# A change to a kernel

A Trainium2 kernel in raw Bass. Each change is traced through the code before it is run; then its result is given, and at the end why.

## The inputs

From the reference program:

~~~python
D_MODEL = 1024
BATCH = 1
SEQ = 256
DEPTH = 4
N_MIXERS = 3
N_A = (DEPTH + 2) // 3
N_B = (DEPTH + 1) // 3
N_C = DEPTH // 3
BLOCK = 128
N_META = 16
PAD = BLOCK - N_META
NEG = -1e30
DEEPNORM_ALPHA = (2.0 * DEPTH) ** 0.25
DEEPNORM_BETA = (8.0 * DEPTH) ** -0.25
LN_EPS = 1e-5
RMS_EPS = 1e-6
FOX_HEADS = 16
FOX_HEAD_DIM = 64
FOX_GATE_BIAS = 4.0
SWA_Q_HEADS = 16
SWA_KV_HEADS = 2
SWA_HEAD_DIM = 64
WINDOW = 128
ROPE_THETA = 500000.0
ROPE_DIM = SWA_HEAD_DIM // 4
MLA_HEADS = 16
MLA_Q_LORA = 384
MLA_KV_LORA = 256
MLA_NOPE = 64
MLA_ROPE = 32
MLA_V = 64
MLA_ROPE_THETA = 10000.0
D_FF = 2816
CONV_W = 3
kernel_name = "hybrid_fox_swa_mla_convffn_trunk"
~~~

The reference program's inputs, by name, type and shape:

~~~text
x: float32 [1, 256, 1024]
meta_tokens: float32 [16, 1024]
ln1_g: float32 [4, 1024]
ln1_b: float32 [4, 1024]
ln2_g: float32 [4, 1024]
ln2_b: float32 [4, 1024]
fox_w_in: float32 [2, 1024, 3088]
fox_b_f: float32 [2, 16]
fox_w_o: float32 [2, 1024, 1024]
swa_w_in: float32 [1, 1024, 1280]
swa_sinks: float32 [1, 16]
swa_w_o: float32 [1, 1024, 1024]
mla_w_a: float32 [1, 1024, 672]
mla_g_q: float32 [1, 384]
mla_g_kv: float32 [1, 256]
mla_w_uq: float32 [1, 384, 1536]
mla_w_ukv: float32 [1, 256, 2048]
mla_w_o: float32 [1, 1024, 1024]
ffn_w_in: float32 [4, 1024, 5632]
ffn_conv_w: float32 [4, 3, 5632]
ffn_conv_b: float32 [4, 5632]
ffn_w_out: float32 [4, 2816, 1024]
~~~

## The kernel

This version passes the check below. Parts that the changes do not touch are left out, as marked.

~~~python
from contextlib import ExitStack
import numpy as np
import concourse.bass as bass
from concourse import mybir
F32 = mybir.dt.float32
F32R = mybir.dt.float32r
ALU = mybir.AluOpType
ACT = mybir.ActivationFunctionType
P = 128
D = 1024
DC = D // P
SEQ = 256
N_META = 16
T = SEQ + N_META
DEPTH = 4
ALPHA = (2.0 * DEPTH) ** 0.25
LN_EPS = 1e-5
RMS_EPS = 1e-6
NEG = -1e30
HEADS = 16
HD = 64
ROPE_DIM = HD // 4
WINDOW = 128
Q_LORA, KV_LORA, MLA_ROPE = 384, 256, 32
D_FF = 2816
FC = D_FF // P
FA = 13
SPLIT = (FA + 1) // 2
LAT = 8
UNIT = 8 * P
RING = 4
CENTER_DVE = 6
CENTER_FIRST = 3
AHEAD = RING - 1
BANKS = 4
O_LEAD, O_LED = 2, 6
X_PARTS = 2
ROW = 288
PAIRS = HEADS // 2
ROPED0 = 1 + PAIRS + 1
CHUNKS = ((0, N_META), (N_META, N_META + P), (N_META + P, T))
TAIL = T - 2 * P
SCOL = ((P + TAIL, P + 2 * TAIL), (0, P + TAIL), (P + 2 * TAIL, P + 2 * TAIL + T))
SW = SCOL[2][1]
KCOL = ((TAIL, 2 * TAIL), (TAIL, P + 2 * TAIL), (0, T))
TURNED = (0, P + 3 * TAIL, 2 * P + 3 * TAIL, P)
PT1, PT2, PTW = T, T + P, T + P + 3 * TAIL
KINDS = tuple(("fox", "swa", "mla")[i % 3] for i in range(DEPTH))
SCALE = {"fox": HD ** -0.5, "swa": HD ** -0.5, "mla": (HD + MLA_ROPE) ** -0.5}
class Stage:
    def __init__(self, name, panels, units, body=None, banks=BANKS, shift=0):
        self.name, self.panels, self.units, self.banks, self.shift = name, panels, units, banks, shift
        self.body = body or len(panels)
        self.turns = len(panels) // self.body
        self.body_units = units // max(1, self.turns)
    def new_units(self, j):
        before = {u for p in self.panels[:j] for u, _, _ in p}
        return sorted({u for u, _, _ in self.panels[j]} - before)
def whole(name, n, body=None, banks=BANKS, shift=0):
    return Stage(name, [[(j, k, k) for k in range(DC)] for j in range(n)], n, body, banks, shift)
QT, KT = Q_LORA // P, KV_LORA // P
ROPE_PANELS = 4
def rope_head(name):
    return Stage(name, [[(0, r * QT + k, k) for k in range(QT)] for r in range(2)], 1, banks=2)
def latent_pairs(name):
    sizes = [QT, QT, KT, QT] + [QT, KT] * (PAIRS - 1)
    first = [sum(sizes[:j]) for j in range(len(sizes))]
    panels = [[((f + k) // DC, (f + k) % DC, k) for k in range(n)] for f, n in zip(first, sizes)]
    return Stage(name, panels, -(-sum(sizes) // DC), banks=2)
DOWN_TILES = (8, 7, 7)
def down(name):
    one = [(u, t, sum(DOWN_TILES[:u]) + t) for u in range(3) for t in range(DOWN_TILES[u])]
    return Stage(name, [[(3 * j + u, t, k) for u, t, k in one] for j in range(DC)], 3 * DC, 4)
MIXER = {
    "fox": [whole("v", 8, 4), whole("qk", 16, banks=2), whole("o", 8, 4)],
    "swa": [whole("vk", 2), whole("q", 8, banks=2), whole("o", 8, 4, shift=2)],
    "mla": [whole("a", 6), rope_head("r"), Stage("vt", [], 2, body=1), latent_pairs("qk"), whole("o", 8, 4)],
}
FFN = [whole("up", 2 * FC, 4), down("down")]
def plan():
    u = p = 0
    layers = []
    for kind in KINDS:
        stages = {}
        for s in MIXER[kind] + FFN:
            stages[s.name] = (s, u, p)
            u += s.units
            p += len(s.panels)
        layers.append(stages)
    return layers, u, p
LAYERS, N_UNITS, _ = plan()
NEXT = [s for a, kind in enumerate(KINDS) for s in
        ("up", MIXER[KINDS[a + 1]][0].name if a + 1 < DEPTH else None)]
LAST_FROM = {"o": N_META - 2, "up": N_META - 2, "down": N_META}
WARM = 20
TABLES = "natural_log_exp_and_others"
ROPES = [sum({"fox": 0, "swa": 1 + 8, "mla": 1 + 4}[k] for k in KINDS[:a + 1]) for a in range(DEPTH)]
def const_columns():
    at, n = {}, 0
    for name, width in (
        ("ident", P), ("ones", P), ("perm_swa", P), ("perm_mla", P),
        ("mask_causal", SW), ("mask_window", SW),
        ("cos_swa", T), ("sin_swa", T), ("cos_mla", T), ("sin_mla", T),
        ("ln", DEPTH * 2 * 2 * DC), ("conv", DEPTH * 2 * FC * 4), ("sinks", HEADS),
        ("gate_b", 2), ("gate_w", 2 * DC * 16), ("rms_g", 5), ("pick", HEADS),
    ):
        at[name] = (n, n + width)
        n += width
    return at, n
CONST, N_CONST = const_columns()
INITS = 8
def build_program(nc, x, weights, consts, out):
    with ExitStack() as ctx:
        def sb(name, shape, dt=F32):
            return ctx.enter_context(nc.sbuf_tensor(name, shape, dt))
        def sem(name):
            return ctx.enter_context(nc.semaphore(name))
        h_all = sb("h", [P, DC + 2, T])
        h, squares = h_all[:, 0:DC], h_all[:, DC:DC + 2]
        h_hi = sb("h_hi", [P, DC, ROW], F32R)[:, :, 0:T]
        h_lo = sb("h_lo", [P, DC, ROW], F32R)[:, :, 0:T]
        hid_hi = sb("hid_hi", [P, FA, ROW], F32R)[:, :, 0:T]
        hid_lo = sb("hid_lo", [P, FA, ROW], F32R)[:, :, 0:T]
        with nc.sbuf_tensor("keys", [P, HEADS, T], F32) as keys:
            pass
        hid2 = sb("hid2", [P, 2, FC - FA, ROW], F32R)[:, :, :, 0:T]
        queries = sb("queries", [P, HEADS, T])
        q_rope = sb("q_rope", [P, 4, T])
        v_tok = sb("v_tok", [P, 3, D])
        raw = [sb(f"raw{s}", [P, UNIT]) for s in range(RING)]
# ... lines 131 to 139 left out
        probs_t = sb("probs_t", [P, 2, PTW])
# ... lines 141 to 151 left out
        ps = ctx.enter_context(nc.psum_tensor("ps", [P, 8, 512], F32))
        def c(name, rows=P):
            a, b = CONST[name]
            return cst[0:rows, a:b]
# ... lines 156 to 188 left out
        class Own:
# ... lines 190 to 201 left out
            def mark(self, ins):
                ins.then_inc(self.s, 1)
                self.k += 1
                return self.i * self.per + (self.off + self.k) if self.looping else self.base + self.k
            def link(self, ins):
                self.eng.wait_ge(self.s, self.mark(ins))
        def bank(p, n=BANKS):
# ... lines 209 to 219 left out
        def turns(eng, n, emit, first=0):
            if n - first == 1:
                emit(first)
            elif n > first:
# ... lines 224 to 227 left out
        def _(sp):
            sp.dma_start(raw[0][:], weights[0]).then_inc(raw_landed[0], 16)
            for n in range(X_PARTS):
                part = slice(n * DC // X_PARTS, (n + 1) * DC // X_PARTS)
# ... lines 232 to 235 left out
            def unit(u, s):
                sp.wait_ge(lo_ready, u - (RING - 1))
                src = weights[u] if isinstance(u, int) else weights[bass.ds(u, 1)].rearrange("a p n -> p (a n)")
                sp.dma_start(raw[s][:], src).then_inc(raw_landed[s], 16)
# ... lines 240 to 245 left out
            for chunk in range(DC):
                sp.wait_ge(out_ready, chunk + 1)
                sp.dma_start(out[chunk], h[:, chunk, N_META:T]).then_inc(out_stored, 16)
            sp.wait_ge(out_stored, 16 * DC)
        @block.tensor
        def _(pe):
            def panel(s, u0, p0, i, j, rhs, ready, t0, freed=None, k0=0):
# ... lines 253 to 256 left out
                elif not (isinstance(pn, int) and pn < s.banks):
# ... lines 258 to 260 left out
                for n, (u, t, k) in enumerate(tiles):
# ... lines 262 to 288 left out
                        whi, wlo = w_hi[slot][:, k * P:(k + 1) * P], w_lo[slot][:, k * P:(k + 1) * P]
                        xhi, xlo = (x_part[:, t0:T] for x_part in rhs(k))
                        m = pe.matmul(b, whi, xhi, start=k == 0, stop=False)
                        if (k == 0 and j == 0 and u0) or (k == DC - 1 and j):
                            m.then_inc(w_used, 1)
                        pe.matmul(b, whi, xlo, start=False, stop=False)
                        m = pe.matmul(b, wlo, xhi, start=False, stop=k == DC - 1)
                        if k == DC - 1:
                            m.then_inc(panel_done, 1)
            def leading_from_h(n, s, u0, p0, count, t0):
                slots = [(u0 + j) % RING for j in range(count)]
                banks = [bank(p0 + j + s.shift)[:, t0:T] for j in range(count)]
                for k in range(DC - 1):
                    at_k = slice(k * P, (k + 1) * P)
                    pe.wait_ge(norm_hi, 8 * n + k + 1)
                    for j, (b, slot) in enumerate(zip(banks, slots)):
                        if k == 0:
                            if p0 + j >= BANKS:
                                pe.wait_ge(bank_free, p0 if s.shift else p0 + j - (BANKS - 1))
                            pe.wait_ge(lo_ready, u0 + j + 1)
                        m = pe.matmul(b, w_hi[slot][:, at_k], h_hi[:, k, t0:T], start=k == 0, stop=False)
                        if k == 0 and j == 0 and u0:
                            m.then_inc(w_used, 1)
                        pe.matmul(b, w_lo[slot][:, at_k], h_hi[:, k, t0:T], start=False, stop=False)
                    pe.wait_ge(h_ready, 8 * n + k + 1)
                    for b, slot in zip(banks, slots):
                        pe.matmul(b, w_hi[slot][:, at_k], h_lo[:, k, t0:T], start=False, stop=False)
                at_k = slice((DC - 1) * P, DC * P)
                pe.wait_ge(h_ready, 8 * n + DC)
                for j, (b, slot) in enumerate(zip(banks, slots)):
                    m = pe.matmul(b, w_hi[slot][:, at_k], h_hi[:, DC - 1, t0:T], start=False, stop=False)
                    if j:
                        m.then_inc(w_used, 1)
                    pe.matmul(b, w_hi[slot][:, at_k], h_lo[:, DC - 1, t0:T], start=False, stop=False)
                    pe.matmul(b, w_lo[slot][:, at_k], h_hi[:, DC - 1, t0:T],
                              start=False, stop=True).then_inc(panel_done, 1)
            def gemm(layer, name, rhs, ready=None, after=None, lead=0, straight=False, led=0):
                s, u0, p0 = LAYERS[layer][name]
                t0 = LAST_FROM.get(name, 0) if layer == DEPTH - 1 else 0
                def turn(i):
                    for j in range(s.body):
                        if isinstance(i, int) and i == 0 and j < lead:
                            if j == 0 and name in ("o", "down"):
                                leading_panels(s, u0, p0, rhs, ready, lead, t0, range(led, DC))
                            elif j == 0:
                                leading_from_h(2 * layer + (name == "up"), s, u0, p0, lead, t0)
                        else:
                            panel(s, u0, p0, i, j, rhs, ready, t0, None, O_LED if name == "o" and i == 0 and j == O_LEAD else 0)
                        if after is not None:
                            after(i, j)
                if straight:
                    for i in range(s.turns):
                        turn(i)
                elif lead:
                    turn(0)
                    turns(pe, s.turns, turn, first=1)
                else:
                    turns(pe, s.turns, turn)
            def from_h(k):
                return h_hi[:, k, :], h_lo[:, k, :]
            def from_first(k):
                return hid_hi[:, k, :], hid_lo[:, k, :]
            def from_latent(first):
                return lambda k: (hid_hi[:, LAT + first + k, :], hid_lo[:, LAT + first + k, :])
            def from_hidden(k):
                return hidden(0, k), hidden(1, k)
            def norm_ready(n):
                return lambda k: pe.wait_ge(h_ready, 8 * n + k + 1)
            n_v = [0]
            def turn_value(m, where):
                b = ps[:, where]
                for ch in (2, 0, 1):
                    a, e = ch * P, min(T, (ch + 1) * P)
                    t = pe.transpose(b[0:e - a, ch * P:(ch + 1) * P], v_t(m)[:, a:e], ident)
                t.then_inc(v_turned, 1)
            def score_latent(a, m):
                if m:
                    pe.wait_ge(masked, HEADS * a + 2 * m)
                for ch, (lo, hi) in enumerate(CHUNKS):
                    hi_q = max(hi, P)
                    for s in range(2):
                        r = slice(HD * s, HD * s + HD)
                        pe.matmul(ps[0:hi_q - lo, 2 + s, slice(*SCOL[ch])], queries[r, m, lo:hi_q],
                                  keys[r, m, slice(*KCOL[ch])], start=True, stop=False)
                    for s in range(2):
                        t = MLA_ROPE * ((2 * m + s) % 4)
                        r = slice(t, t + MLA_ROPE)
                        ins = pe.matmul(ps[0:hi_q - lo, 2 + s, slice(*SCOL[ch])],
                                        queries[r, PAIRS + m // 2, lo:hi_q], keys[r, PAIRS, slice(*KCOL[ch])],
                                        start=False, stop=True)
                ins.then_inc(scored, 2)
            def score_pair(a, kind, m):
                if m:
                    pe.wait_ge(masked, HEADS * a + 2 * m)
                fox = kind == "fox"
                if fox:
                    for s in range(2):
                        hn = 2 * m + s
                        r = slice(HD * s, HD * s + HD)
                        pe.matmul(ps[:, 2 + s, 0:SW], pick[r, hn:hn + 1].broadcast_to([HD, P]),
                                  dec[r], start=True, stop=False)
                for ch, (lo, hi) in enumerate(CHUNKS):
                    hi_q = max(hi, P)
                    for s in range(2):
                        r = HD * s
                        ins = pe.matmul(ps[0:hi_q - lo, 2 + s, slice(*SCOL[ch])], queries[r:r + HD, m, lo:hi_q],
                                        keys[r:r + HD, m if fox else m // 4, slice(*KCOL[ch])],
                                        start=not fox, stop=not fox or ch == 2)
                ins.then_inc(scored, 2)
            def turn(a, hn):
                h0 = HEADS * a
                pe.wait_ge(normed, h0 + hn + 1)
                if hn >= 2:
                    pe.wait_ge(pt_copied, h0 + hn - 1)
                b, pr = ps[:, 4 + hn % 2], probs[:, hn % 4]
                for n, col in enumerate(TURNED):
                    t = pe.transpose(b[:, n * P:(n + 1) * P], pr[:, col:col + P], ident)
                t.then_inc(transposed, 1)
            def mix(a, kind, m):
                pe.wait_ge(pt_copied, HEADS * a + 2 * m + 2)
                pe.wait_ge(o_split, PAIRS * a + m)
                if m == 0:
                    pe.wait_ge(v_corners, 32 * (a + 1))
                for t in range(3):
                    for s in range(2):
                        hn = 2 * m + s
                        col = (hn // 8 if kind == "swa" else hn) * HD
                        o, pt = ps[HD * s:HD * s + HD, 6], probs_t[:, s]
                        if t < 2:
                            dst, src = o[:, (0, N_META + P)[t]:T], pt[:, (0, PT1)[t]:(PT1, PT2)[t]]
                        else:
                            dst = o[:, 0:3 * P].rearrange("p (g c) -> p g c", g=3)[:, :, 0:TAIL]
                            src = pt[:, PT2:PTW].rearrange("p (g c) -> p g c", g=3)
                        ins = pe.matmul(dst, v_tok[:, t, col:col + HD], src, start=t == 0, stop=t == 2)
                ins.then_inc(mixed, 1)
            def output(n, stage, rhs, ready=None, after=None, lead=0, led=0):
                p0 = LAYERS[n // 2][stage][2]
                gemm(n // 2, stage, rhs, ready, after, lead=lead, straight=True, led=led)
                pe.wait_ge(sums_added, 6 * (n + 1))
                pe.matmul(ps[:, 5, 0:T], ones, totals[:, 0, :], start=True, stop=False)
                pe.matmul(ps[:, 6, 0:T], ones, totals[:, 1, :], start=True, stop=False)
                pe.wait_ge(bank_free, p0 + 8)
                pe.matmul(ps[:, 5, 0:T], ones, h[:, 7, :], start=False, stop=True).then_inc(mean_done, 1)
                pe.wait_ge(squared, 8 * n + 8)
                pe.matmul(ps[:, 6, 0:T], ones, squares[:, 1, :], start=False, stop=True).then_inc(sq_mean_done, 1)
                if n < 2 * DEPTH - 1:
                    slot = LAYERS[(n + 1) // 2][NEXT[n]][1] % RING
                    pe.wait_ge(hi_ready, LAYERS[(n + 1) // 2][NEXT[n]][1] + 1)
                    with pe.Fori(0, WARM // 4):
                        for _ in range(4):
                            pe.matmul(ps[:, 7, 0:T], w_hi[slot][:, 0:P], w_hi[slot][:, P:P + T], start=True, stop=True)
            def third_panel(a, ks):
                s, u0, p0 = LAYERS[a]["o"]
                t0 = LAST_FROM["o"] if a == DEPTH - 1 else 0
                b, slot = bank(p0 + O_LEAD + s.shift)[:, t0:T], (u0 + O_LEAD) % RING
                pe.wait_ge(masked, HEADS * (a + 1))
                pe.wait_ge(lo_ready, u0 + O_LEAD + 1)
                for k in ks:
                    whi, wlo = (w[slot][:, k * P:(k + 1) * P] for w in (w_hi, w_lo))
                    xhi, xlo = (x_part[:, t0:T] for x_part in from_first(k))
                    pe.matmul(b, whi, xhi, start=k == 0, stop=False)
                    pe.matmul(b, whi, xlo, start=False, stop=False)
                    pe.matmul(b, wlo, xhi, start=False, stop=False)
            def o_ready(a, kind, k):
                if k == 0:
                    pe.wait_ge(bank_free, LAYERS[a]["o"][2])
                if k == O_LED and kind != "mla":
                    turn(a, HEADS - 2)
                    turn(a, HEADS - 1)
                if k == O_LED:
                    third_panel(a, range(0, 3))
                if k == DC - 1:
                    mix(a, kind, PAIRS - 1)
                    third_panel(a, range(3, O_LED))
                pe.wait_ge(o_split, PAIRS * a + k + 1)
            def lead_o(a, kind, ks):
                s, u0, p0 = LAYERS[a]["o"]
                t0 = LAST_FROM["o"] if a == DEPTH - 1 else 0
                leading_panels(s, u0, p0, from_first, lambda k: o_ready(a, kind, k), O_LEAD, t0, ks)
            n_swap = [0]
            n_fox = 0
            for a, kind in enumerate(KINDS):
                nr = norm_ready(2 * a)
                if kind == "fox":
                    pv, (sq, uq, pq) = LAYERS[a]["v"][2], LAYERS[a]["qk"]
                    def value(m):
                        pe.wait_ge(bank_free, pv + m + 1)
                        if m >= 2:
                            pe.wait_ge(v_copied, n_v[0] + m - 1)
                        turn_value(m, 4 + m % 2)
                    def after_v(i, j):
                        m = i * 4 + j
                        if m == 1 and a == 0:
                            pe.wait_ge(const_landed, 16)
                        if m >= 3:
                            value(m - 3)
                        if m == 2:
                            pe.wait_ge(gate_split, 1)
                            for k in range(DC):
                                ghi, glo = (g[:, n_fox, k, :] for g in gate_parts)
                                out_ = ps[0:16, 6, 0:T]
                                pe.matmul(out_, ghi, h_hi[:, k, :], start=k == 0, stop=False)
                                pe.matmul(out_, ghi, h_lo[:, k, :], start=False, stop=False)
                                g = pe.matmul(out_, glo, h_hi[:, k, :], start=False, stop=k == DC - 1)
                            g.then_inc(gate_done, 1)
                    gemm(a, "v", from_h, nr, after=after_v, lead=3 if a else 1)
                    def pair_panel(j):
                        if j % 2 == 0 and j >= 2:
                            pe.wait_ge(taken, PAIRS * n_fox + j // 2)
                        panel(sq, uq, pq, 0, j, from_h, None, 0, pq + j - 3 if j < 2 else None)
                    for m in range(PAIRS + 1):
                        if m == 1:
                            pe.wait_ge(decay_done, n_fox + 1)
                        if m:
                            pe.wait_ge(taken, PAIRS * n_fox + m)
                            pe.wait_ge(bank_free, pq + 2 * m)
                            score_pair(a, kind, m - 1)
# ... lines 506 to 526 left out
                elif kind == "swa":
# ... lines 528 to 532 left out
                    def swap(src, done, where=7):
# ... lines 534 to 536 left out
                        pe.matmul(ps[:, where, 0:T], perm, src, start=True, stop=True).then_inc(swapped, 1)
# ... lines 538 to 562 left out
                else:
# ... lines 564 to 569 left out
                    def sum_squares(ks):
# ... lines 571 to 575 left out
                        for n, (lo, hi) in enumerate(cols):
                            for k in ks:
                                ins = pe.matmul(ps[0:hi - lo, 5 if is_q else 4, n:n + 1], y[:, k % 4, lo:hi],
                                                ones[:, 0:1], start=k == ks[0], stop=k == ks[-1])
                        ins.then_inc(lat_sum, len(ks))
                    def swap(src):
                        pe.wait_ge(roped, n_swap[0])
                        pe.matmul(ps[:, 7, 0:T], perm, src, start=True, stop=True).then_inc(swapped, 1)
# ... lines 584 to 592 left out
                    def value_panel(n):
                        chunk, half = n // 2, n % 2
                        lo, hi = chunk * P, min(T, (chunk + 1) * P)
                        if n >= 2:
                            pe.wait_ge(vt_copied, n - 1)
                        out_ = ps[0:hi - lo, 2 + n % 2]
                        for k in range(KT):
# ... lines 600 to 603 left out
                            xhi, xlo = (x[:, LAT + QT + k, lo:hi] for x in (hid_hi, hid_lo))
# ... lines 605 to 620 left out
                    for n, (lo, hi) in enumerate(((0, P), (P, 2 * P), (2 * P, T))):
                        ins = pe.matmul(ps[:, 6, lo:hi], lat_col[0:hi - lo, 1, n:n + 1].broadcast_to([hi - lo, P]),
                                        ident[0:hi - lo, 0:hi - lo], start=True, stop=True)
                    ins.then_inc(lat_spread, 1)
# ... lines 625 to 647 left out
                        if m in (1, 4):
                            swap_rope(2 + m // 4)
                        if m >= 2:
                            turn(a, 2 * m - 4)
                            turn(a, 2 * m - 3)
                        if 3 <= m < PAIRS:
                            mix(a, kind, m - 3)
                    lead_o(a, kind, range(5, O_LED))
                    turn(a, HEADS - 2)
                    turn(a, HEADS - 1)
                    mix(a, kind, PAIRS - 2)
                def after_o(i, j):
                    if i * 4 + j == O_LEAD - 1:
                        pe.wait_ge(masked, HEADS * (a + 1))
                output(2 * a, "o", from_first, lambda k: o_ready(a, kind, k), after_o, O_LEAD, O_LED)
                gemm(a, "up", from_h, norm_ready(2 * a + 1), lead=3)
                output(2 * a + 1, "down", from_hidden, lambda k: pe.wait_ge(hid_ready, FC * a + k + 1))
        @block.scalar
        def _(act):
            own = Own(act, act_own)
            def split_hi(u):
                u, slot, rounds = u
                act.wait_ge(raw_landed[slot], rounds * 16)
                if not (isinstance(u, int) and u < RING):
                    act.wait_ge(w_used, u - (RING - 1))
                act.activation(w_hi[slot][:], raw[slot][:], ACT.Copy).then_inc(hi_ready, 1)
            def units_of(layer, name, i, j):
                s, u0, _ = LAYERS[layer][name]
                for u in s.new_units(j):
                    first = u0 + u + AHEAD
                    if isinstance(i, int) and i * s.body_units + first >= N_UNITS:
                        continue
                    yield (i * s.body_units + first, first % RING,
                           i * (s.body_units // RING) + (first // RING + 1)
                           if s.turns > 1 else first // RING + 1)
            def gemm(layer, name, evac=None, links=0, straight=False):
                s, _, p0 = LAYERS[layer][name]
                def turn(i):
                    own.turn(i, links)
                    for j in range(s.body):
                        for u in units_of(layer, name, i, j):
                            split_hi(u)
                        if evac is not None:
                            evac(i, j, i * s.body + (p0 + j))
                if straight:
                    for i in range(s.turns):
                        turn(i)
                else:
                    turns(act, s.turns, turn)
                own.turned(s.turns)
            n_v = [0]
            def copy_value(m, where):
                act.wait_ge(v_turned, n_v[0] + m + 1)
                b = ps[:, where]
                act.activation(v_tok[32:48, 2, m * P:(m + 1) * P], b[0:16, 2 * P:3 * P], ACT.Copy)
                act.activation(v_tok[:, 0:2, m * P:(m + 1) * P],
                               b[:, 0:2 * P].rearrange("p (c n) -> p c n", c=2), ACT.Copy).then_inc(v_copied, 1)
            def corner_values(cols):
                for n, chunk in enumerate((1, 0)):
                    act.dma_start(v_tok[TAIL * n:TAIL * n + TAIL, 2, 0:cols],
                                  v_tok[0:TAIL, chunk, 0:cols]).then_inc(v_corners, 16)
            def exps(a, kind, hn):
                h0, s = HEADS * a, hn % 2
                act.wait_ge(masked, h0 + hn + 1)
                if hn >= 4:
                    act.wait_ge(transposed, h0 + hn - 3)
                if kind == "swa":
                    a0, _ = CONST["sinks"]
                    act.activation(sink_exp[:, s, :], stats[:, s, 0, :], ACT.Exp, bias=cst[:, a0 + hn:a0 + hn + 1])
                for ch, (lo, hi) in enumerate(CHUNKS):
                    r = hi - lo
                    ins = act.activation(probs[0:r, hn % 4, slice(*SCOL[ch])],
                                         scores[0:r, s, slice(*SCOL[ch])], ACT.Exp, scale=-1.0,
                                         bias=stats[0:r, s, 0, ch:ch + 1],
                                         accum_out=stats[0:r, s, 1, ch:ch + 1])
                ins.then_inc(exped, 1)
            def copy_turned(a, hn):
                s = hn % 2
                act.wait_ge(transposed, HEADS * a + hn + 1)
                if hn >= 2:
                    act.wait_ge(mixed, PAIRS * a + hn // 2)
                b = ps[:, 4 + s]
                act.activation(probs_t[:, s, N_META:PT2], b[:, 0:3 * P], ACT.Copy)
                act.activation(probs_t[0:32, s, PT2:PT2 + 2 * TAIL].rearrange("p (g c) -> p g c", g=2),
                               b[0:32, 3 * P:4 * P].rearrange("p (g c) -> p g c", c=TAIL)[:, 0:8:7, :], ACT.Copy)
                act.activation(probs_t[32:48, s, PT2 + 2 * TAIL:PTW], b[32:48, 4 * P - TAIL:4 * P],
                               ACT.Copy).then_inc(pt_copied, 1)
            def out_hi(a, m):
                act.wait_ge(mixed, PAIRS * a + m + 1)
                act.activation(hid_hi[:, m, :], ps[:, 6, 0:T], ACT.Copy).then_inc(o_hi, 1)
            def split_panel(a, name, j):
                for u in units_of(a, name, 0, j):
                    split_hi(u)
            def square(n, k):
                p0 = LAYERS[n // 2]["down" if n % 2 else "o"][2]
                act.wait_ge(bank_free, p0 + k + 1)
                if k >= 2:
                    act.wait_ge(sums_added, 6 * n + max(1, k - 2))
                elif n and k == 1:
                    act.wait_ge(sq_mean_done, n)
                act.activation(squares[:, k % 2, :], h[:, k, :], ACT.Square).then_inc(squared, 1)
            def output(n, stage):
                def after(i, j, pn):
                    k = i * 4 + j
                    if k == 1 and n % 2:
                        act.preload_act_table_set(TABLES)
                    if k:
                        square(n, k - 1)
                gemm(n // 2, stage, after, straight=True)
                square(n, 7)
                act.wait_ge(mean_done, n + 1)
                act.activation(mean_sq, ps[:, 5, 0:T], ACT.Square).then_inc(mean_squared, 1)
                act.activation(mean, ps[:, 5, 0:T], ACT.Copy).then_inc(mean_copied, 1)
                act.wait_ge(var_done, n + 1)
                own.link(act.activation(rstd[:], rstd[:], ACT.Ln, bias=eps[:, 0:1]))
                act.activation(rstd[:], rstd[:], ACT.Exp, scale=-0.5).then_inc(std_done, 1)
                last = n == 2 * DEPTH - 1
                for k in range(DC):
                    act.wait_ge(rescaled, 8 * n + k + 1)
                    beta = ln_par[:, n, 1, k:k + 1]
                    if last:
                        act.activation(h[:, k, :], h[:, k, :], ACT.Identity, bias=beta).then_inc(out_ready, 1)
                    else:
                        act.activation(h_hi[:, k, :], h[:, k, :], ACT.Identity, bias=beta).then_inc(norm_hi, 1)
            def affine(n, ks):
                for k in ks:
                    act.wait_ge(h_ready, 8 * (n + 1) + k + 1)
                    act.activation(h[:, k, :], h[:, k, :], ACT.Identity,
                                   bias=ln_par[:, n, 1, k:k + 1]).then_inc(affine_done, 1)
            act.preload_act_table_set(TABLES)
            split_hi((0, 0, 1))
            for k in range(DC):
                if k % (DC // X_PARTS) == 0:
                    act.wait_ge(x_landed[k * X_PARTS // DC], 16)
                act.activation(h_hi[:, k, :], h[:, k, :], ACT.Copy).then_inc(norm_hi, 1)
            for u in range(1, AHEAD):
                split_hi((u, u, 1))
            n_fox = 0
            for a, kind in enumerate(KINDS):
                if kind == "fox":
                    pq = LAYERS[a]["qk"][2]
                    def gate_act_ops():
                        z, mag, e, u1, lnu = (y[0:16, 0, :], y[0:16, 1, :], y[0:16, 2, :], y[0:16, 3, :],
                                              gated[0:16, :])
                        act.wait_ge(gate_done, n_fox + 1)
                        gb = CONST["gate_b"][0] + n_fox
                        bias = cst[0:16, gb:gb + 1]
                        act.activation(z, ps[0:16, 6, 0:T], ACT.Identity, bias=bias)
                        own.link(act.activation(mag, ps[0:16, 6, 0:T], ACT.Abs, bias=bias))
                        own.link(act.activation(e, mag, ACT.Exp, scale=-1.0))
                        own.link(act.activation(u1, e, ACT.Identity, bias=1.0))
                        act.activation(lnu, u1, ACT.Ln).then_inc(gate_act, 1)
                    for m in range(PAIRS):
                        split_panel(a, "v", m)
                        if a and m == 0:
                            affine(2 * a - 1, range(DC))
                        if m == 1 and a == 0:
                            act.wait_ge(const_landed, 16)
                            act.wait_ge(init_done, INITS)
                            act.activation(gate_hi[:], c("gate_w"), ACT.Copy).then_inc(gate_hi_done, 1)
                        if m >= 3:
                            copy_value(m - 3, 4 + (m - 3) % 2)
                        if m == 3:
                            gate_act_ops()
                    def take_q(m):
                        act.wait_ge(panel_done, pq + 2 * m + 1)
                        act.activation(queries[:, m, :], bank(pq + 2 * m, 2), ACT.Copy,
                                       scale=SCALE["fox"]).then_inc(taken, 1)
                    for m in range(PAIRS + 1):
# ... lines 817 to 841 left out
                elif kind == "swa":
# ... lines 843 to 863 left out
                else:
# ... lines 865 to 873 left out
                    def latent_root(dst, src, n):
                        over = (SCALE["mla"] ** -2, 1.0)[n]
                        rows = dst.shape[0]
                        return act.activation(dst, src, ACT.Sqrt, scale=float(D) / (Q_LORA, KV_LORA)[n] * over,
                                              bias=eps[0:rows, (3, 1)[n]:(4, 2)[n]])
# ... lines 879 to 894 left out
                    def take_r(r):
# ... lines 896 to 900 left out
                        act.activation(y[:, 2 + r % 2, :], bank(p, 2), ACT.Copy).then_inc(bank_free, 1)
                    def copy_vt(n):
                        chunk, half = n // 2, n % 2
                        rows = min(T, (chunk + 1) * P) - chunk * P
# ... lines 905 to 907 left out
                        r0 = 32 if chunk == 2 else 0
                        act.activation(v_tok[r0:r0 + rows, chunk, half * 512:half * 512 + 512], ps[0:rows, 2 + n % 2],
                                       ACT.Copy, scale=lat_col[0:rows, 1, chunk:chunk + 1]).then_inc(vt_copied, 1)
                    def take_q(m):
                        p = pq + 2 + 2 * m if m else pq + 1
                        act.wait_ge(panel_done, p + 1)
                        act.activation(queries[:, m, :], bank(p, 2), ACT.Copy).then_inc(q_taken, 1)
# ... lines 915 to 917 left out
                    act.activation(squares[:, 1, :], ps[:, 6, 0:T], ACT.Copy).then_inc(lat_std, 1)
# ... lines 919 to 960 left out
                def hidden_hi(k, dst):
                    act.wait_ge(gate_mul, k + 1)
                    act.activation(dst, gated[:], ACT.Copy).then_inc(hid_hi_done, 1)
                def up_turn(least):
                    def turn(i):
                        for j in range(4):
# ... lines 967 to 978 left out
                            col = (lambda w: par[:, idx, w:w + 1]) if isinstance(idx, int) else \
                                (lambda w: par[:, bass.ds(idx, 1), w])
                            act.wait_ge(panel_done, i * 4 + (pu + j + 1))
                            act.activation(y[:, j, :], bank(pu + j), ACT.Identity,
                                           scale=col(2), bias=col(3)).then_inc(conv_begun, 1)
# ... lines 984 to 991 left out
        def _(pool):
# ... lines 993 to 997 left out
            for buf, value in ((stats[:], 1.0), (v_tok[:, 2], 0.0), (probs_t[:], 0.0), (probs[:], 0.0)):
# ... lines 999 to 1006 left out
            for a, kind in enumerate(KINDS):
                norm(2 * a, "o")
                pu = LAYERS[a]["up"][2]
                def gate(k, slot, hi, lo):
# ... lines 1011 to 1017 left out
                    pool.tensor_tensor(lo, gated[:], hi.bitcast(F32), ALU.subtract).then_inc(hid_ready, 1)
# ... lines 1019 to 1031 left out
        def _(dve):
# ... lines 1033 to 1074 left out
            def rope(qn, swap_no, cos, sin, dst, rows=P, where=7):
                tt(y[0:rows, 0, :], qn[0:rows], cos[0:rows], ALU.mult)
                dve.wait_ge(swapped, swap_no)
                own.link(tt(y[0:rows, 1, :], ps[0:rows, where, 0:T], sin[0:rows], ALU.mult))
                return tt(dst, y[0:rows, 0, :], y[0:rows, 1, :], ALU.add)
            def mask_scores(a, kind, hn):
# ... lines 1081 to 1083 left out
                for ch, (lo, hi) in enumerate(CHUNKS):
                    r, cols = hi - lo, slice(*SCOL[ch])
                    ins = dve.tensor_tensor_reduce(
                        out=scores[0:r, s, cols], in0=ps[0:r, 2 + s, cols],
                        in1=mask[0:r, cols], scale=q_scale[0:r, ch:ch + 1] if kind == "mla" else -1.0,
                        scalar=neg_sinks[0:r, hn:hn + 1] if kind == "swa" else 3.0e38, op0=ALU.add, op1=ALU.min,
                        accum_out=stats[0:r, s, 0, ch:ch + 1])
                ins.then_inc(masked, 1)
            def normalise(a, kind, hn):
# ... lines 1093 to 1099 left out
                for ch, (lo, hi) in enumerate(CHUNKS):
                    pr = probs[0:hi - lo, hn % 4, slice(*SCOL[ch])]
                    ins = dve.tensor_scalar(pr, pr, rinv[0:hi - lo, s, ch:ch + 1], None, ALU.mult)
                ins.then_inc(normed, 1)
# ... lines 1104 to 1106 left out
            def output(n, stage):
                def with_square(i):
                    return h_all[:, i:DC + i % 2 + 1:DC + i % 2 - i]
                def add_sums(k):
# ... lines 1111 to 1113 left out
                    elif n:
# ... lines 1115 to 1165 left out
            for a, kind in enumerate(KINDS):
                if kind == "fox":
# ... lines 1168 to 1185 left out
                    def decay_rows():
# ... lines 1187 to 1189 left out
                        row, keys0 = both[:, 0:SW], SCOL[2][0] + TAIL
                        total = both[:, keys0:keys0 + T]
                        own.link(dve.tensor_tensor_scan(total, zero, lnu, 0.0, ALU.mult, ALU.add))
                        copy(row[:, slice(*SCOL[0])], total[:, 0:CHUNKS[0][1]])
                        copy(row[:, SCOL[2][0]:keys0], total[:, 2 * P:T])
                        own.link(copy(row[:, slice(*SCOL[1])], total[:, 0:CHUNKS[1][1]]))
                        copy(dec[HD:HD + 16], row)
# ... lines 1197 to 1223 left out
                    def take_k(m):
                        dve.wait_ge(panel_done, pq + 2 * m + 2)
                        b = bank(pq + 2 * m + 1, 2)
                        copy(keys[:, m, 0:TAIL], b[:, 2 * P:T])
                        copy(keys[:, m, TAIL:T], b[:, 0:2 * P]).then_inc(bank_free, 2)
# ... lines 1229 to 1245 left out
                elif kind == "swa":
# ... lines 1247 to 1260 left out
                    def rope_keys():
                        own.link(rope(q_rope[:, 0, :], base, cos, sin, q_rope[:, 0, :], where=6))
                        for g in range(2):
                            for r in range(2):
                                src = q_rope[64 * g:64 * g + 64, 0, :]
                                copy(keys[64 * r:64 * r + 64, g, 0:TAIL], src[:, 2 * P:T])
                                ins = copy(keys[64 * r:64 * r + 64, g, TAIL:T], src[:, 0:2 * P])
                        ins.then_inc(roped, 1)
# ... lines 1269 to 1293 left out
                else:
# ... lines 1295 to 1316 left out
                    def rope_key_rows():
# ... lines 1318 to 1323 left out
                        tt(keys[:, PAIRS, 0:TAIL], one[:, 2 * P:T], two[:, 2 * P:T], ALU.add)
                        tt(keys[:, PAIRS, TAIL:T], one[:, 0:2 * P], two[:, 0:2 * P],
# ... lines 1326 to 1334 left out
                    def take_k(m):
# ... lines 1336 to 1338 left out
                        tt(keys[:, m, 0:TAIL], b[:, 2 * P:T], kv_rstd[:, 2 * P:T], ALU.mult)
                        tt(keys[:, m, TAIL:T], b[:, 0:2 * P], kv_rstd[:, 0:2 * P], ALU.mult).then_inc(bank_free, 2)
# ... lines 1341 to 1378 left out
                def conv(i, j, b, pn):
                    idx = i * 4 + j
                    par = conv_par[:, a]
                    col = (lambda w: par[:, idx, w:w + 1]) if isinstance(idx, int) else \
# ... lines 1383 to 1385 left out
                    own.link(dve.scalar_tensor_tensor(yj[:, 1:T], b[:, 0:T - 1], col(1), yj[:, 1:T],
                                                      ALU.mult, ALU.add))
                    dve.scalar_tensor_tensor(yj[:, 2:T], b[:, 0:T - 2], col(0), yj[:, 2:T],
# ... lines 1389 to 1401 left out
def down_units(w):
# ... lines 1403 to 1405 left out
    for u, n in enumerate(DOWN_TILES):
# ... lines 1407 to 1409 left out
def layer_units(a, kind, inp):
# ... lines 1411 to 1415 left out
    elif kind == "swa":
        w = inp["swa_w_in"][j]
        kd = 2 * HD
        mixer = [units(m) for m in (w[:, D + kd:], w[:, D:D + kd], w[:, :D], inp["swa_w_o"][j])]
    else:
# ... lines 1421 to 1425 left out
        uq = inp["mla_w_uq"][j].reshape(Q_LORA, HEADS, HD + MLA_ROPE)
        ukv = inp["mla_w_ukv"][j].reshape(KV_LORA, HEADS, 2 * HD)
        rope = panels(uq[:, :, HD:].reshape(Q_LORA, HEADS * MLA_ROPE))
        queries, keys = panels(uq[:, :, :HD].reshape(Q_LORA, D)), panels(ukv[:, :, :HD].reshape(KV_LORA, D))
        tiles = [rope[2][:, k] for k in range(QT)]
        for m in range(PAIRS):
            tiles += [queries[m][:, k] for k in range(QT)] + [keys[m][:, k] for k in range(KT)]
# ... lines 1433 to 1436 left out
        values = np.ascontiguousarray(ukv[:, :, HD:].reshape(KT, P, D))
        mixer = [units(wide), units(uq[:, :, HD:].reshape(Q_LORA, HEADS * MLA_ROPE), 2)[:1], values, qk,
# ... lines 1439 to 1455 left out
def masks():
    both = []
    for window in (T, WINDOW):
        m = np.full((P, SW), NEG, np.float32)
        for ch, (lo, hi) in enumerate(CHUNKS):
            q, k = np.arange(lo, hi)[:, None], np.arange(hi)[None, :]
            seen = (k <= q) & ((q - k < window) | (k < N_META))
            seen = np.roll(seen, TAIL, 1) if ch == 2 else seen
            m[:hi - lo, slice(*SCOL[ch])] = np.where(seen, 0.0, NEG)
        both.append(m)
    return both
def const_block(inp):
    block = np.zeros((P, N_CONST), np.float32)
    def put(name, a, rows=P):
        lo, hi = CONST[name]
        block[:rows, lo:hi] = a.reshape(rows, hi - lo)
    put("ident", np.eye(P, dtype=np.float32))
    put("ones", np.full((P, P), 1.0 / D, np.float32))
    for name, args in (("swa", (ROPE_DIM, 500000.0, HD)), ("mla", (MLA_ROPE, 10000.0, MLA_ROPE))):
# ... lines 1475 to 1495 left out
def kernel(**inputs):
# ... lines 1497 to 1500 left out
    arrays = {
        "in_x": np.ascontiguousarray(tokens.T.reshape(DC, P, T)),
        "in_weights": np.concatenate([u for a, kind in enumerate(KINDS) for u in layer_units(a, kind, inp)], 0),
# ... lines 1504 to 1513 left out
~~~

## The check

Each version is built for the chip and then run in the instruction-level simulator with its race detector on. The run must end, and the outputs must be finite and agree with the reference within bounds. A version can fail by a data race, a semaphore race, a deadlock, NaN or inf, wrong values, a read of memory that it has not written, or a refusal by the build. The simulator fills memory that was never written with NaN and refuses most reads of bytes that still belong to an earlier tile. The race detector takes semaphore waits and drains, with what follows from them, as order. Queue order serves between TensorE's matmuls and transposes, except in the row-tile case below; on another engine it does not order a compute instruction's write after an earlier compute instruction's read, whatever the distance. It also counts as data races, when nothing orders them, two engines on one PSUM bank and 32-partition quadrant, reads included; two matmuls from different row tiles of one tiling mode into one bank and quadrant; and two Pool instructions in which different Q7 cores both read or both write the same 16 partitions, the cores being counted from each operand's start partition. A wait on an engine's compute instruction covers its earlier compute instructions. Most reads of SBUF or PSUM bytes last written under another tensor's name are refused, padding included.

## Change 1, to the kernel above

~~~diff
--- before.py
+++ after.py
@@ -44,7 +44,7 @@
 SW = SCOL[2][1]
 KCOL = ((TAIL, 2 * TAIL), (TAIL, P + 2 * TAIL), (0, T))
 TURNED = (0, P + 3 * TAIL, 2 * P + 3 * TAIL, P)
-PT1, PT2, PTW = T, T + P, T + P + 3 * TAIL
+PT1, PT2, PTW = T, T + P, T + P + 2 * TAIL
 KINDS = tuple(("fox", "swa", "mla")[i % 3] for i in range(DEPTH))
 SCALE = {"fox": HD ** -0.5, "swa": HD ** -0.5, "mla": (HD + MLA_ROPE) ** -0.5}
 class Stage:
@@ -409,17 +409,22 @@
                 pe.wait_ge(o_split, PAIRS * a + m)
                 if m == 0:
                     pe.wait_ge(v_corners, 32 * (a + 1))
-                for t in range(3):
+                for t in range(4):
                     for s in range(2):
                         hn = 2 * m + s
                         col = (hn // 8 if kind == "swa" else hn) * HD
                         o, pt = ps[HD * s:HD * s + HD, 6], probs_t[:, s]
+                        rows, chunk = slice(0, P), min(t, 2)
                         if t < 2:
                             dst, src = o[:, (0, N_META + P)[t]:T], pt[:, (0, PT1)[t]:(PT1, PT2)[t]]
+                        elif t == 2:
+                            rows = slice(0, 2 * TAIL)
+                            dst = o[:, 0:2 * P].rearrange("p (g c) -> p g c", g=2)[:, :, 0:TAIL]
+                            src = pt[rows, PT2:PTW].rearrange("p (g c) -> p g c", g=2)
                         else:
-                            dst = o[:, 0:3 * P].rearrange("p (g c) -> p g c", g=3)[:, :, 0:TAIL]
-                            src = pt[:, PT2:PTW].rearrange("p (g c) -> p g c", g=3)
-                        ins = pe.matmul(dst, v_tok[:, t, col:col + HD], src, start=t == 0, stop=t == 2)
+                            rows = slice(2 * TAIL, 3 * TAIL)
+                            dst, src = o[:, 2 * P:T], pt[rows, PTW - TAIL:PTW]
+                        ins = pe.matmul(dst, v_tok[rows, chunk, col:col + HD], src, start=t == 0, stop=t == 3)
                 ins.then_inc(mixed, 1)
             def output(n, stage, rhs, ready=None, after=None, lead=0, led=0):
                 p0 = LAYERS[n // 2][stage][2]
@@ -728,9 +733,8 @@
                     act.wait_ge(mixed, PAIRS * a + hn // 2)
                 b = ps[:, 4 + s]
                 act.activation(probs_t[:, s, N_META:PT2], b[:, 0:3 * P], ACT.Copy)
-                act.activation(probs_t[0:32, s, PT2:PT2 + 2 * TAIL].rearrange("p (g c) -> p g c", g=2),
-                               b[0:32, 3 * P:4 * P].rearrange("p (g c) -> p g c", c=TAIL)[:, 0:8:7, :], ACT.Copy)
-                act.activation(probs_t[32:48, s, PT2 + 2 * TAIL:PTW], b[32:48, 4 * P - TAIL:4 * P],
+                act.activation(probs_t[0:48, s, PT2:PTW].rearrange("p (g c) -> p g c", g=2),
+                               b[0:48, 3 * P:4 * P].rearrange("p (g c) -> p g c", c=TAIL)[:, 0:8:7, :],
                                ACT.Copy).then_inc(pt_copied, 1)
             def out_hi(a, m):
                 act.wait_ge(mixed, PAIRS * a + m + 1)
~~~

### Trace

1. The diff, hunk by hunk.
 - Constants: `PTW` falls from `T + P + 3 * TAIL` to `T + P + 2 * TAIL`. It sets the width of `probs_t`, shape `[P, 2, PTW]`.
 - `mix` on TensorE: the loop grows from three to four values of `t`. `t == 2` now reads rows 0:32 and writes two column groups. The new `t == 3` reads rows 32:48 and writes one. Output is bank 6; operands are `v_tok` and `probs_t`; `mixed` is incremented by the last matmul.
 - `copy_turned` on ScalarE: two copies out of bank `4 + s` become one over partitions 0:48 into `probs_t[0:48, s, PT2:PTW]`. It carries `pt_copied`.

2. Numbers. P = 128, T = 272, TAIL = 16. `CHUNKS` = (0,16), (16,144), (144,272). `SCOL` = (144,160), (0,144), (160,432), and `TURNED` = (0, 176, 304, 128). PT1 = 272, PT2 = 400, and PTW goes from 448 to 432. The tile shrinks by 16 fp32 per slot, so space is not at risk.

3. What does the fourth transposed block hold? It turns columns 128:256 of `probs`.
 - Partitions 0:16 are keys 128..143 for queries 16..143.
 - Partitions 16:32 are keys 0..15 for chunk 0, with queries 0..15 in the first 16 columns.
 - Partitions 32:48 are the tail keys 256..271 for queries 144..271.

 The slice `[:, 0:8:7, :]` with c = 16 takes groups 0 and 7, columns 384:400 and 496:512 of the bank.

4. Does the merged copy put these where the matmuls look?
 - Columns 400:416 get group 0 and 416:432 get group 7.
 - On partitions 0:16, group 0 is queries 16..31 against keys 128..143, causally masked. Group 7 is queries 128..143.
 - On partitions 16:32, group 0 is queries 0..15. Group 7 is rows 112..127 of chunk 0's columns, which chunk 0 (16 rows) never writes; the Pool loop names `(probs[:], 0.0)` for them.
 - On partitions 32:48, group 7 is 144 + 112..127, queries 256..271, as the old third group had.

 The values are in place.

5. Is the copy legal? Input and output are `[48, 2, 16]` fp32, both starting at partition 0, PSUM to SBUF on ScalarE. The newly read group 0 on partitions 32:48 was written by the same transpose `b[:, n * P:(n + 1) * P]`, over all 128 partitions. The wait `act.wait_ge(transposed, HEADS * a + hn + 1)` covers it. The write over `probs_t` from the previous pair waits on `act.wait_ge(mixed, PAIRS * a + hn // 2)`. For hn = 2 that is 8a + 1, the count after mix m = 0. `pt_copied` still rises once per head.

6. Does the arithmetic of `mix` remain complete? Take m = 0, s = 0.
 - t = 0: K = 128, columns 0:272, start.
 - t = 1: K = 128, columns 144:272, source 272:400.
 - t = 2: `v_tok[0:32, 2]` with `pt[0:32, 400:432]`. The destination `o[:, 0:256]` split in two groups gives columns 0:16 and 128:144.
 - t = 3: `v_tok[32:48, min(3,2)=2]` with `pt[32:48, 416:432]`, destination columns 256:272.

 Rows 0:32 of `v_tok[:, 2]` are the corners (tokens 128..143, then 0..15) and rows 32:48 the tail from `copy_value`. The old third group had zeros on rows 0:32 and the first two had zeros on 32:48, so each product dropped was zero. In serial order the sum is right. The has_written bits set by t = 0 cover all 272 columns, so t = 2 and t = 3 add.

7. Are the operand positions legal? K = 32 from partition 0, and K = 16 from partition 32 for both operands. The Trainium skill on TensorE says the row tile follows the start partition of `lhsT`/`rhs` at 0/32/64/96, and the column tile the output's start. Outputs start at 0 or 64 with M = 64. All are allowed starts. `score_latent` already uses 32-row operands at 0, 32, 64 and 96.

8. Which row tiles do the matmuls use, and can two meet in a bank and quadrant? t = 0 and t = 1 take all 128 rows. Issue order at the end is:
 - t = 2, s = 0: row tile 0, K = 32, output partitions 0:64 of bank 6.
 - t = 2, s = 1: row tile 0, K = 32, output partitions 64:128.
 - t = 3, s = 0: row tile 32, K = 16 (which fits a 32-row tile), output partitions 0:64 of bank 6.
 - t = 3, s = 1: row tile 32, output partitions 64:128.

 t = 2 and t = 3 at s = 0 therefore use different row tiles, 0 and 32, of one mode (32 rows by 64 columns). Both write bank 6, quadrants 0 and 1.

9. Does anything order them? Between them stands only the s = 1 matmul of the same mode. The last waits are above the loop: `pt_copied`, `o_split`, `v_corners`. None stands between t = 2 and t = 3. Queue order is the only order, and the check does not accept it across row tiles. The PSUM page of the Trainium skill states that two TensorE writes from different row tiles of one tiling mode into one bank and quadrant raise the collision error, and that at four or more fp32 columns this was measured. Here there are 32 and 16 columns. The columns differ (0:16 and 128:144 against 256:272), but the rule goes by bank and quadrant, so disjoint columns do not help.

10. Could the passing code contain the same shape, which would weaken the finding? `score_latent` accumulates K = 64 tiles and K = 32 tiles into one bank `2 + s`. Those are different modes, and within the K = 32 set each bank sees a single row tile per m. The next m waits on `masked`. `score_pair` at s = 0 and 1 uses rows 0:64 and 64:128 but banks 2 and 3. The old `mix` always used 128 rows. So the same-mode pair into one bank is new.

11. Remaining places. `mixed` hangs on the last matmul, one increment per pair, so `out_hi` and `copy_turned` counts hold. `stop` on t = 3 alone resembles the old code, where the stopping matmul also covered only part of the bank. No wait count changed, so no deadlock arises.

12. Weighing. Layout and arithmetic survive. The certain fault is step 9's: it occurs in the first `mix(0, "fox", 0)` on every schedule, since no wait can separate the two matmuls. It repeats at s = 1 on quadrants 2 and 3. Nothing earlier in the program is disturbed. The forecast is a data race reported on PSUM bank 6 between the `t == 2` and `t == 3` matmuls.

Verdict before the run: it fails with a data race (chance of passing: 5 in 100).

### Result

The version failed with a data race.

~~~text
PsumBankConflict: PSUM bank conflict (core 0): PE WRITE(ps) and the earlier PE WRITE(ps) both use PSUM bank 6, partitions 0-31, and nothing orders them: the earlier instruction is PE instruction #413 and engine PE is only synchronized with PE instructions through #384. PSUM collision: two Tensor Engine matmuls from different row tiles (stationary operands at SBUF partitions 0 and 32, tiling mode 32x64) write the same PSUM bank quadrant (partitions 0-63 and 0-63) without ordering. The PE array runs different row tiles of one tiling mode concurrently; on trn2 this is NRT error 1004 (PSUM_COLLISION) at 4 or more fp32 columns per matmul and silently wrong sums at 1-2 columns.
Prior Instruction I-606 :  PE Matmult out=[dt.float32@ps_set+3072:[[4096, 64], [128, 2], [1, 16]]] in=[dt.float32@probs_t_set+400:[[864, 32], [1, 32]], dt.float32@v_tok_set+2048:[[3072, 32], [1, 64]]] start_tensor_calc=False stop_tensor_calc=False tile_size=(32, 64) tile_position=(0, 0) 
Current Instruction I-608 :  PE Matmult out=[dt.float32@ps_set+3328:[[4096, 64], [1, 16]]] in=[dt.float32@probs_t_set+28064:[[864, 16], [1, 16]], dt.float32@v_tok_set+100352:[[3072, 16], [1, 64]]] start_tensor_calc=False stop_tensor_calc=True tile_size=(32, 64) tile_position=(32, 0) 
~~~

## Trying a fix

Steps 8 and 9 found this: I-606 is the `t == 2`, `s == 0` matmul at row tile 0, and I-608 (instruction #608) the `t == 3` one at 32, both in bank 6. A repair must make `t == 3` wait for the `t == 2` matmuls' completion.

~~~diff
--- before.py
+++ after.py
@@ -151,4 +151,5 @@
         q_scale = sb("q_scale", [P, 3])
         ps = ctx.enter_context(nc.psum_tensor("ps", [P, 8, 512], F32))
+        corners_mixed = sem("corners_mixed")
         def c(name, rows=P):
             a, b = CONST[name]
@@ -411,4 +412,6 @@
                     pe.wait_ge(v_corners, 32 * (a + 1))
                 for t in range(4):
+                    if t == 3:
+                        pe.wait_ge(corners_mixed, PAIRS * a + m + 1)
                     for s in range(2):
                         hn = 2 * m + s
@@ -426,4 +429,6 @@
                             dst, src = o[:, 2 * P:T], pt[rows, PTW - TAIL:PTW]
                         ins = pe.matmul(dst, v_tok[rows, chunk, col:col + HD], src, start=t == 0, stop=t == 3)
+                        if t == 2 and s == 1:
+                            ins.then_inc(corners_mixed, 1)
                 ins.then_inc(mixed, 1)
             def output(n, stage, rhs, ready=None, after=None, lead=0, led=0):
~~~

The increment sits on the `t == 2`, `s == 1` matmul, so the wait covers both heads' corner matmuls before row tile 32 starts. The count rises once per pair, reaching 32 over four layers, and its producer precedes the wait in the queue, so no deadlock follows. The remaining risks are one more semaphore against an unprinted total and a second fault that the first one hid; layout and sums traced clean. Chance of passing: 88 in 100.

The patched version passed the check.

The run confirms the wait: the check passed and the outputs agree with the reference; the patched version was not run on a chip. It cures the fault and keeps the merged copy, the narrower `PTW` and four `t` values. The wait is slightly wider than the rule asks: `t == 3` at s = 0 also waits for the `t == 2` matmul of s = 1, which writes other quadrants. "(instruction #608)" is false: I-608 is a name, and the message's #413 is the earlier instruction. That a repair "must" make `t == 3` wait is too strict: matmuls kept in one row tile, as before the change, need no such wait.

## Why change 1 failed

The deciding rule is in the check's text and on the PSUM page of the Trainium skill: different row tiles of one mode may not write one bank and quadrant unordered, and queue order does not serve there. Before the change every matmul of `mix` took 128 rows, so there was no second row tile. The fault is one of the chip too: error 1004 was measured at four or more fp32 columns.

The trace in hindsight. The forecast was right; steps 8 and 9 decided it. The refusal confirms the K = 16 operand's tile in step 7 and the s = 0 pair of step 8. That the s = 1 pair would also be refused was not run by itself. The patched version's pass bears out step 6: with the order supplied, the sums come out right. Step 4 rests on a fill of `probs` whose loop header alone is printed, and the pass agrees with it.

To carry over. When a full-height matmul is split into shorter contractions starting at different SBUF partitions, work out each piece's row tile and mode. Two different row tiles of one mode need separate PSUM banks or quadrants, or a wait or an explicit drain between them, even when their columns are disjoint.
